# A change to a kernel

A Trainium2 kernel in raw Bass. Each change is traced through the code before it is run; then its result is given, and at the end why.

## The inputs

From the reference program:

~~~python
D_MODEL = 1024
BATCH = 1
SEQ = 1024
DEPTH = 1
DEC_BATCH = 8
DEC_SEQ = 1
PAST_LEN = 1024
PAGE_SIZE = 128
N_ADA = 6
EPS = 1e-6
NEG_INF = -1e30
ROPE_THETA = 500000.0
MLA_HEADS = 8
Q_LORA = 256
KV_LORA = 128
QK_NOPE = 64
QK_ROPE = 32
QK_DIM = QK_NOPE + QK_ROPE
V_HEAD = 64
LAT_DIM = KV_LORA + QK_ROPE
Q_BLOCK = 128
DIL_GROUPS = ((128, 1), (512, 4), (2048, 16))
N_DIL_GROUPS = 3
DIL_HEADS = 4
DIL_HEAD_DIM = 128
ROT_DIM = DIL_HEAD_DIM // 4
PEER_HEADS = 8
N_KEYS = 128
N_EXPERTS = N_KEYS * N_KEYS
PK_DIM = 256
PK_HALF = PK_DIM // 2
PEER_TOPK = 16
PEER_BLOCK = 256
O_KVL = Q_LORA
O_KR = O_KVL + KV_LORA
O_DIL = O_KR + QK_ROPE
O_GATE = O_DIL + 3 * N_DIL_GROUPS * DIL_HEADS * DIL_HEAD_DIM
IN_COLS = O_GATE + 2 * D_MODEL
MLA_OUT = MLA_HEADS * V_HEAD
DIL_OUT = DIL_HEADS * DIL_HEAD_DIM
kernel_name = 'hybrid_mla_dilated_peer_step'
~~~

## The kernel

This version passes the check below. Parts that the changes do not touch are left out, as marked.

~~~python
from contextlib import ExitStack
import concourse.bass as bass
import numpy as np
from concourse import mybir
F32 = mybir.dt.float32
F32R = mybir.dt.float32r
I32 = mybir.dt.int32
U32 = mybir.dt.uint32
ACT = mybir.ActivationFunctionType
ALU = mybir.AluOpType
AX = mybir.AxisListType
P = 128
D = 1024
# ... lines 14 to 20 left out
TILES = [(t * P, P) for t in range(NPR // P)] + [(NPR, NSA)]
# ... lines 22 to 24 left out
QL, KVL, ROPE, NOPE = 256, 128, 32, 64
QK = NOPE + ROPE
LAT = KVL + ROPE
# ... lines 28 to 32 left out
PAGE, NPAGE, PAST = 128, 8, 1024
# ... lines 34 to 49 left out
    def loop(self, i, per, first=0):
        self.base, self.per = self.n, per
# ... lines 52 to 67 left out
def sub_slice(g, b, row0=0):
    first, step = sub_tokens(g, b)
# ... lines 70 to 83 left out
    def sb(name, shape, dt=F32):
        return ctx.enter_context(nc.sbuf_tensor(name, shape, dt))
# ... lines 86 to 120 left out
        ins = pe.matmul(bank[:, 0:CH], c.ones[:, :], sq[:, k, :], start=(k == 0), stop=(k == n - 1))
# ... lines 122 to 131 left out
def stage_ada(c):
    nc, IN = c.nc, c.IN
    SL = 4
    with ExitStack() as ctx:
        sb = lambda name, shape: ctx.enter_context(nc.sbuf_tensor(name, shape, F32))
# ... lines 137 to 146 left out
        with nc.Block() as block:
# ... lines 148 to 165 left out
            def _(dve):
# ... lines 167 to 169 left out
                dve.tensor_tensor(sc[:], sig[:], cT[:], ALU.mult).then_inc(silu, 1)
# ... lines 171 to 186 left out
def stage_norm(c, name, src, n, into=None):
    nc = c.nc
    with ExitStack() as ctx:
        sb = lambda t, shape: ctx.enter_context(nc.sbuf_tensor(f"{name}_{t}", shape, F32))
# ... lines 191 to 195 left out
        s = {t: c.sem(f"{name}_{t}") for t in ("sq", "sum", "root", "inv", "xn", "h", "h_sample")}
# ... lines 197 to 199 left out
        with nc.Block() as block:
# ... lines 201 to 205 left out
            def _(act):
                for k in range(KD):
                    act.wait_ge(x_in[k], 16)
                    if k >= 2:
                        act.wait_ge(s["sum"], k - 1)
                    act.activation(sq[k % 2][:], x[:, k], ACT.Square).then_inc(s["sq"], 1)
                act.wait_ge(s["sum"], KD)
                for i in range(NCH):
                    act.activation(root[:, i * CH:(i + 1) * CH], c.ps[i][:, 0:CH], ACT.Sqrt,
                                   scale=1.0 / D, bias=c.eps[:]).then_inc(s["root"], 1)
                act.wait_ge(s["h_sample"], 1)
                for k in range(KD):
                    act.wait_ge(s["xn"], k + 1)
                    act.activation(h[:, k, 0:NPR], tmp[:, k, 0:NPR], ACT.Identity,
                                   scale=gs[:, k, 0:1], bias=sh[:, k, 0:1]).then_inc(s["h"], 1)
            @block.tensor
            def _(pe):
                for k in range(KD):
# ... lines 224 to 227 left out
                    ins.then_inc(s["sum"], 1)
            @block.vector
            def _(dve):
# ... lines 231 to 241 left out
                dve.tensor_tensor(h[:, :, NPR:TOK], ts, sh[:, :, 1:], ALU.add).then_inc(s["h_sample"], 1)
                for k in range(KD):
                    dve.tensor_tensor(tmp[:, k, 0:NPR], x[:, k, 0:NPR], inv[:, 0:NPR], ALU.mult).then_inc(s["xn"], 1)
# ... lines 245 to 262 left out
    ins = dve.tensor_tensor(out[:, :, RH:2 * RH], t[2], t[3], ALU.add)
# ... lines 264 to 267 left out
def stage_mla_project(c):
    nc, IN, OUT = c.nc, c.IN, c.OUT
    HB = MH // 2
    with ExitStack() as ctx:
        sb = lambda t, shape: ctx.enter_context(nc.sbuf_tensor("mp_" + t, shape, F32))
# ... lines 273 to 294 left out
        A, B, KV, TR, KN, V, X0, X1 = c.ps
# ... lines 296 to 298 left out
        with nc.Block() as block:
# ... lines 300 to 312 left out
            def _(pe):
# ... lines 314 to 342 left out
                def turn_heads(t, x, mm, copied, fin):
                    n = TILES[t][1]
                    pe.wait_ge(fin, t + 1)
                    for half, bank in ((0, X0), (1, X1)):
                        if fin is s["q_fin"]:
                            pe.wait_ge(s["kT_copy"], 2 * t + half + 1)
                        elif t:
                            pe.wait_ge(s["qT_copy"], 2 * t - 1 + half)
# ... lines 351 to 355 left out
                for t, (t0, n) in enumerate(TILES):
# ... lines 357 to 359 left out
                    pe.transpose(TR[:, 0:n], lat[t % 2][0:n, 0:KVL], c.ident[0:n, 0:n]).then_inc(s["tr"], 1)
# ... lines 361 to 371 left out
            def _(act):
# ... lines 373 to 381 left out
                for i in range(NCH):
                    act.wait_ge(s["zsum"], i + 1)
                    act.activation(inv[:, i * CH:(i + 1) * CH], c.ps[6 + i % 2][:, 0:CH], ACT.Sqrt,
                                   scale=1.0 / QL, bias=c.eps[:]).then_inc(s["root"], 1)
                for t, (t0, n) in enumerate(TILES):
                    if t:
                        act.wait_ge(s["qT_mm"], 2 * t)
                    for half, bank in ((0, A), (1, B)):
                        act.wait_ge(s["q_mm"], 2 * t + half + 1)
                        hs = slice(half * HB, (half + 1) * HB)
                        src = bank[0:n, 0:HB * QK].rearrange("p (h d) -> p h d", d=QK)
                        act.activation(qs[0:n, hs, :], src, ACT.Copy).then_inc(s["q_copy"], 1)
# ... lines 394 to 402 left out
                    act.activation(lat[t % 2][0:n, :], KV[0:n, 0:LAT], ACT.Copy).then_inc(s["kv_copy"], 1)
# ... lines 404 to 413 left out
                    act.activation(ckT[:, 0:n], TR[:, 0:n], ACT.Copy).then_inc(s["trc"], 1)
# ... lines 415 to 418 left out
                    act.activation(kf[0:n, :, 0:NOPE], src, ACT.Copy).then_inc(s["kn_copy"], 1)
                    act.activation(ksq[0:n], src, ACT.Square).then_inc(s["kn_copy"], 1)
                    act.wait_ge(s["v_mm"], t + 1)
                    if n == P:
                        act.activation(c.Vm[:, t, :], V[:, :], ACT.Copy).then_inc(s["v_copy"], 1)
# ... lines 424 to 426 left out
                    for half, bank in ((0, X0), (1, X1)):
                        act.wait_ge(s["kT_mm"], 2 * t + half + 1)
                        dst = c.KT[:, :, t0:t0 + n] if n == P else c.KTs
                        act.activation(dst[:, half * HB:(half + 1) * HB, :],
                                       bank[0:QK, :].rearrange("p (h q) -> p h q", q=P)[:, :, 0:n],
                                       ACT.Copy).then_inc(s["kT_copy"], 1)
            @block.vector
            def _(dve):
# ... lines 435 to 445 left out
                for t, (t0, n) in enumerate(TILES):
                    L = lat[t % 2]
                    dve.wait_ge(s["q_copy"], 4 * t + 4)
                    dve.tensor_reduce(ss_q[0:n], qsq[0:n], AX.X, ALU.add).then_inc(s["q_ss"], 1)
# ... lines 450 to 452 left out
                    dve.scalar_tensor_tensor(out=L[0:n, 0:KVL], in0=L[0:n, 0:KVL], scalar=one[0:n, 2:3],
                                             in1=c.rows[0:n, R_KVL:R_KVL + KVL], op0=ALU.mult,
                                             op1=ALU.mult).then_inc(s["lat"], 1)
# ... lines 456 to 464 left out
                    dve.tensor_scalar(ss_k[0:n], ss_k[0:n], one[0:n, 3:4], None, ALU.add).then_inc(s["k_ss"], 1)
# ... lines 466 to 468 left out
                    dve.tensor_tensor(kf[0:n, :, NOPE:QK], krr[0:n].to_broadcast([n, MH, ROPE]),
                                      inv_k[0:n].unsqueeze(2).to_broadcast([n, MH, ROPE]),
                                      ALU.mult).then_inc(s["k_fin"], 1)
                    for half, bank in ((0, X0), (1, X1)):
                        dve.wait_ge(s["qT_mm"], 2 * t + half + 1)
# ... lines 474 to 479 left out
def stage_attention(c, name, heads, width, QT, KT, V, span, finish, normed):
    nc = c.nc
    NT = NPR // P
    units = [(b, h) for b in range(NT) for h in range(heads)]
    U = len(units)
    HW = heads * width
# ... lines 486 to 489 left out
    ends = [max(i for i, g in enumerate(turns) if g[0] == u) + 1 for u in range(U)]
    kd = QT.shape[0]
    with ExitStack() as ctx:
        sb = lambda t, shape: ctx.enter_context(nc.sbuf_tensor(f"{name}_{t}", shape, F32))
# ... lines 494 to 497 left out
        s = {t: c.sem(f"{name}_{t}") for t in "mm nmax exp turn copy pv out tile".split()}
# ... lines 499 to 511 left out
        def values(pe, u):
            b, h = units[u]
            k0, nb, _, _ = span(b)
            pe.wait_ge(s["copy"], ends[u])
# ... lines 516 to 521 left out
        with nc.Block() as block:
            @block.tensor
            def _(pe):
                scores(pe, 0)
                scores(pe, 1)
                for u, (b, h) in enumerate(units):
                    k0, nb, _, _ = span(b)
                    pe.wait_ge(s["exp"], u + 1)
                    for i, (v, j0, n) in enumerate(turns):
                        if v == u:
# ... lines 532 to 536 left out
                            ins.then_inc(s["turn"], 1)
# ... lines 538 to 547 left out
            def _(act):
                def exps(u):
# ... lines 550 to 552 left out
                    if u >= 2:
                        act.wait_ge(s["turn"], ends[u - 2])
                        act.wait_ge(s["exp"], u - 1)
                    ot = o[b % 2]
                    for j in range(0, w, 512):
                        n = min(512, w - j)
                        acc = ot[:, HW + heads + h:HW + heads + h + 1] if j == 0 else rs[:, 2 + u % 2:3 + u % 2]
                        ins = act.activation(prob[u % 2][:, j:j + n], S[u % 2][j // 512][:, 0:n], ACT.Exp,
                                             bias=ot[:, HW + h:HW + h + 1], accum_out=acc)
                    if w > 512:
                        c.astep(act, ins)
                        acc = ot[:, HW + heads + h:HW + heads + h + 1]
# ... lines 565 to 567 left out
                for u, (b, h) in enumerate(units):
                    if u + 1 < U:
                        exps(u + 1)
                    for i, (v, j0, n) in enumerate(turns):
                        if v == u:
                            act.wait_ge(s["turn"], i + 1)
                            if u >= 2:
                                act.wait_ge(s["pv"], u - 1)
                            act.activation(pT[u % 2][:, j0:j0 + n, :],
                                           PT[i % 2][:, 0:n * P].rearrange("p (j q) -> p j q", q=P),
                                           ACT.Copy).then_inc(s["copy"], 1)
# ... lines 579 to 582 left out
            def _(dve):
                def maxima(u):
# ... lines 585 to 590 left out
                    at = (m0 % 4) * P
# ... lines 592 to 633 left out
class TurnOutput:
# ... lines 635 to 645 left out
    def scalar(self, act, b, o, s):
        act.wait_ge(self.used, b + 1)
        act.activation(self.dst[:, :, b * P:(b + 1) * P], self.c.ps[7][:].rearrange("p (k q) -> p k q", q=P),
                       ACT.Copy).then_inc(self.copied, 1)
# ... lines 650 to 657 left out
def stage_mla_sample(c):
    nc, IN = c.nc, c.IN
    R = MH * NSA
# ... lines 661 to 663 left out
    with ExitStack() as ctx:
        sb = lambda t, shape, dt=F32: ctx.enter_context(nc.sbuf_tensor("ms_" + t, shape, dt))
        table = sb("page_table", [1, NSA * NPAGE], I32)
        rows = sb("rows", [P, NSA * NPAGE, LAT])
# ... lines 668 to 670 left out
        diag = sb("diag", [R, NSA])
# ... lines 672 to 693 left out
        with nc.Block() as block:
# ... lines 695 to 705 left out
            def _(pe):
# ... lines 707 to 712 left out
                def turn(q):
                    b, half = divmod(q, 2)
# ... lines 715 to 726 left out
                for q in range(NQ):
                    b, half = divmod(q, 2)
# ... lines 729 to 754 left out
                pe.transpose(c.ps[5][0:NSA, 0:R], sc[:, PAST:PAST + NSA], c.ident[0:R, 0:R]).then_inc(s["pt"], 1)
# ... lines 756 to 770 left out
            def _(act):
                for dst, src in ((w_ukT, "w_ukT"), (w_uk, "w_uk"), (w_uv, "w_uv"), (diag, "diag")):
                    act.dma_start(dst[:], IN[src]).then_inc(s["w_in"], 16)
                def copies(q):
# ... lines 775 to 777 left out
                    act.activation(cT[q % 2][:], c.ps[q % 2][:], ACT.Copy).then_inc(s["trc"], 1)
                    act.activation(krT[q % 2][:], c.ps[2 + q % 2][0:ROPE, :], ACT.Copy).then_inc(s["trc"], 1)
# ... lines 780 to 791 left out
                act.activation(ms[:], ms[:], ACT.Sqrt, scale=1.0 / QK, bias=c.eps[:]).then_inc(s["root"], 1)
                act.wait_ge(s["invt"], 1)
                for i in range(2):
                    act.activation(invT[:, i * 512:(i + 1) * 512], c.ps[i][0:R, :], ACT.Copy).then_inc(s["invc"], 1)
# ... lines 796 to 798 left out
                act.activation(pT[:], c.ps[4][:].rearrange("p (j r) -> p j r", r=R), ACT.Copy).then_inc(s["ptc"], 1)
                act.activation(pTn[:], c.ps[5][0:NSA, 0:R], ACT.Copy).then_inc(s["ptc"], 1)
            @block.vector
            def _(dve):
# ... lines 803 to 805 left out
                dve.tensor_scalar(qg[:], c.QTs[0:NOPE].rearrange("p h b -> p (h b)"), c.gT[0:NOPE, 18:19], None,
                                  ALU.mult).then_inc(s["prep"], 1)
# ... lines 808 to 826 left out
                for b in range(NSA):
                    if b + 1 < NSA:
                        rope_keys(b + 1)
                    for j in range(NPAGE):
                        n = b * NPAGE + j
                        dve.wait_ge(s["sq"], n + 1)
                        dve.tensor_reduce(ms[:, j, :, b], ksq[n % 2][:], AX.X, ALU.add).then_inc(s["red"], 1)
# ... lines 834 to 851 left out
                dve.tensor_scalar(sc[:], sc[:], st[:, 2:3], None, ALU.mult).then_inc(s["norm"], 1)
# ... lines 853 to 863 left out
def stage_dilated_project(c, g, w, wh, wl, sb):
    nc, IN, OUT = c.nc, c.IN, c.OUT
    NB = len(TILES)
    if True:
# ... lines 868 to 887 left out
        def high_parts(act, ch):
# ... lines 889 to 892 left out
            for k in range(KD):
                if g == 0 and ch == 0:
                    act.activation(c.hh[:, k], c.hT[:, k], ACT.Copy).then_inc(s["h_hi"], 1)
                act.activation(wh[:, k], w[ch % 2][:, k], ACT.Copy).then_inc(s["w_hi"], 1)
# ... lines 897 to 903 left out
        with nc.Block() as block:
# ... lines 905 to 911 left out
            def _(sp):
                for v in range(n_norm):
# ... lines 914 to 916 left out
                    for rows, dst in lots:
                        sp.dma_start(dst, z[v % 3][rows].rearrange("p h d -> p (h d)")).then_inc(k_out[v % 3], 16)
# ... lines 919 to 931 left out
            def _(pe):
                def turn(v):
# ... lines 934 to 960 left out
            def _(act):
                def turned(v):
# ... lines 963 to 969 left out
                    act.activation(dst, c.ps[4 + v % 2][:].rearrange("p (h q) -> p h q", q=P)[:, :, 0:n],
                                   ACT.Copy).then_inc(s["trc"], 1)
                high_parts(act, 0)
                for v, (ch, b) in enumerate(units):
# ... lines 974 to 978 left out
                    if ch == 2:
                        dst = c.dV[:, b, :] if b < NB - 1 else c.dvs[:, g, :]
                        act.activation(dst, src, ACT.Copy).then_inc(s["vcopy"], 1)
                    else:
# ... lines 983 to 987 left out
                        act.activation(z[v % 3][0:n], src, ACT.Copy).then_inc(s["zcopy"], 1)
# ... lines 989 to 997 left out
            def _(dve):
                tn = Turn()
                low_parts(dve, 0)
                for v in range(n_norm):
# ... lines 1002 to 1008 left out
                    dve.tensor_reduce(t[0:n, 0], sq[0:n], AX.X, ALU.add).then_inc(s["ss"], 1)
# ... lines 1010 to 1060 left out
def stage_dilated_combine(c):
    nc = c.nc
    W = GW + 2 * DH
    with ExitStack() as ctx:
        sb = lambda t, shape: ctx.enter_context(nc.sbuf_tensor("dc_" + t, shape, F32))
# ... lines 1066 to 1071 left out
        s = {t: c.sem("dc_" + t) for t in "diff exp y turn copy".split()}
        NT = NPR // P
        with nc.Block() as block:
# ... lines 1075 to 1082 left out
            def _(dve):
                for t in range(NT):
# ... lines 1085 to 1097 left out
                    if t >= 2:
                        dve.wait_ge(s["turn"], t - 1)
                    Y = y[t % 2]
                    for g in range(NG):
                        for h in range(DH):
                            cols = slice(h * DE, (h + 1) * DE)
                            if g == 0:
                                ins = dve.tensor_scalar(Y[:, cols], X[:, g, cols], e[:, g, h:h + 1], None, ALU.mult)
                            else:
                                ins = dve.scalar_tensor_tensor(out=Y[:, cols], in0=X[:, g, cols],
                                                               scalar=e[:, g, h:h + 1], in1=Y[:, cols],
                                                               op0=ALU.mult, op1=ALU.add)
# ... lines 1110 to 1113 left out
            def _(act):
                for t in range(NT):
                    act.wait_ge(s["diff"], t + 1)
                    act.activation(e[:], e[:], ACT.Exp).then_inc(s["exp"], 1)
                    act.wait_ge(s["turn"], t + 1)
                    act.activation(c.o_dilT[:, :, t * P:(t + 1) * P],
                                   c.ps[t % 2][:].rearrange("p (k q) -> p k q", q=P), ACT.Copy).then_inc(s["copy"], 1)
            @block.tensor
            def _(pe):
                for t in range(NT):
# ... lines 1124 to 1126 left out
                    for k in range(GW // P):
                        ins = pe.transpose(c.ps[t % 2][:, k * P:(k + 1) * P], y[t % 2][:, k * P:(k + 1) * P],
                                           c.ident[:, :])
                    ins.then_inc(s["turn"], 1)
def stage_dilated_sample(c):
    nc, IN = c.nc, c.IN
    R = DH * NSA
    KROWS = [128, 128, 64]
    with ExitStack() as ctx:
        sb = lambda t, shape, dt=F32: ctx.enter_context(nc.sbuf_tensor("ds_" + t, shape, dt))
        kv = [sb(f"kv{i}", [P, 2, 2 * GW]) for i in range(3)]
        V = [sb(f"v{g}", [P, NSA, GW]) for g in range(NG)]
# ... lines 1139 to 1141 left out
        diag = sb("diag", [R, NSA])
# ... lines 1143 to 1146 left out
        s = {t: c.sem("ds_" + t) for t in "diag zero kT t new fill nmax exp norm pt ptc out qz vv".split()}
        kv_in = [c.sem(f"ds_kv_in{i}") for i in range(3)]
        pairs = [(g, b) for g in range(NG) for b in range(0, NSA, 2)]
        with nc.Block() as block:
            @block.sync
            def _(sp):
                sp.dma_start(diag[:], IN["diag"][0:R]).then_inc(s["diag"], 16)
# ... lines 1154 to 1166 left out
            def _(act):
                for i, (g, b) in enumerate(pairs):
                    n = KROWS[g]
                    act.wait_ge(kv_in[i % 3], 32 * (i // 3 + 1))
                    act.activation(V[g][0:n, b:b + 2, :], kv[i % 3][0:n, :, GW:], ACT.Copy).then_inc(s["vv"], 1)
# ... lines 1172 to 1174 left out
                act.activation(pT[:], c.ps[2][:, 0:NG * R].rearrange("p (g r) -> p g r", r=R), ACT.Copy)\
                   .then_inc(s["ptc"], 1)
                act.activation(pTn[:], c.ps[3][0:NSA, 0:NG * R].rearrange("p (g r) -> p g r", r=R), ACT.Copy)\
                   .then_inc(s["ptc"], 1)
            @block.vector
            def _(dve):
# ... lines 1181 to 1185 left out
                for i, (g, b) in enumerate(pairs):
# ... lines 1187 to 1189 left out
                    c.vstep(dve, dve.tensor_tensor(q, kv[i % 3][0:n, :, 0:GW], q, ALU.mult))
                    dve.tensor_reduce(sT[0:n, g, :, b:b + 2], q.rearrange("p b (h e) -> p h b e", e=DE),
                                      AX.X, ALU.add).then_inc(s["kT"], 1)
                dve.wait_ge(s["new"], 1)
                dve.wait_ge(s["diag"], 16)
                dve.tensor_copy(sc[:, :, 0:P], c.ps[0][0:R, 0:NG * P].rearrange("p (g k) -> p g k", k=P))
                c.vstep(dve, dve.tensor_tensor(
                    sc[:, :, P:], c.ps[1][0:R, 0:NG * NSA].rearrange("p (g k) -> p g k", k=NSA),
                    diag[:].unsqueeze(1).to_broadcast([R, NG, NSA]), ALU.add))
# ... lines 1199 to 1202 left out
                dve.tensor_scalar(sc[:], sc[:], st[:, 2:3], None, ALU.mult).then_inc(s["norm"], 1)
# ... lines 1204 to 1206 left out
            def _(pe):
                pe.wait_ge(s["qz"], 1)
                pe.wait_ge(s["kT"], len(pairs))
                for g in range(NG):
                    pe.transpose(c.ps[0][0:R, g * P:(g + 1) * P], sT[:, g].rearrange("p h b -> p (h b)"), c.ident[:, :])
# ... lines 1212 to 1217 left out
                for g in range(NG):
                    pe.transpose(c.ps[2][:, g * R:(g + 1) * R], sc[:, g, 0:P], c.ident[0:R, 0:R])
                for g in range(NG):
                    ins = pe.transpose(c.ps[3][0:NSA, g * R:(g + 1) * R], sc[:, g, P:P + NSA], c.ident[0:R, 0:R])
# ... lines 1222 to 1236 left out
def stage_mix(c):
    nc, IN = c.nc, c.IN
    KO = GW // P
    with ExitStack() as ctx:
        sb = lambda t, shape, dt=F32: ctx.enter_context(nc.sbuf_tensor("mx_" + t, shape, dt))
# ... lines 1242 to 1251 left out
        s = {n: c.sem("mx_" + n) for n in "w_hi w_lo mm sig y y_hi y_lo out_mm out stored".split()}
# ... lines 1253 to 1258 left out
        def w_high(act, n):
            act.wait_ge(w_in[n % 2], 64 * (n // 2 + 1) if n < KD else 64 * (KD // 2) + 16 * ((n - KD) // 2 + 1))
            act.activation(wh[n % 2][:, used(n)], w[n % 2][:, used(n)], ACT.Copy).then_inc(s["w_hi"], 1)
# ... lines 1262 to 1267 left out
        with nc.Block() as block:
# ... lines 1269 to 1290 left out
            def _(pe):
                for u, (m, i) in enumerate(units):
# ... lines 1293 to 1298 left out
                    for n, (src, at) in enumerate(((c.o_mlaT, 0), (c.o_dilT, KO))):
                        for k in range(KO):
                            pe.matmul(bank[2 + n][:, 0:CH], wb[m % 2][:, at + k, :], src[:, k, cols],
# ... lines 1302 to 1322 left out
            def _(act):
# ... lines 1324 to 1335 left out
                for k in range(KD):
                    act.activation(y_parts[0][:, k], y[:, k], ACT.Copy).then_inc(s["y_hi"], 1)
# ... lines 1338 to 1340 left out
            def _(dve):
                w_low(dve, 0)
                w_low(dve, 1)
                for u, (m, i) in enumerate(units):
                    dve.wait_ge(s["sig"], u + 1)
                    for n in range(2):
                        ins = dve.tensor_tensor(t[u % 2][:, n], sg[u % 2][:, n], c.ps[4 * (u % 2) + 2 + n][:, 0:CH],
                                                ALU.mult)
                    c.vstep(dve, ins)
                    dve.tensor_tensor(y[:, m, i * CH:(i + 1) * CH], t[u % 2][:, 0], t[u % 2][:, 1], ALU.add)\
# ... lines 1351 to 1358 left out
                for u, (m, i) in enumerate(units):
# ... lines 1360 to 1364 left out
                    ins = dve.scalar_tensor_tensor(out=x[:, m, a:e], in0=ps[:, 0:e - a], scalar=gate1[:, m, 0:1],
                                                   in1=x[:, m, a:e], op0=ALU.mult, op1=ALU.add)
                    if i == NCH - 1:
                        c.vstep(dve, dve.tensor_tensor(ts[:, m], ps[:, e - a:CH], gate1[:, m, 1:], ALU.mult))
                        ins = dve.tensor_tensor(x[:, m, NPR:TOK], x[:, m, NPR:TOK], ts[:, m], ALU.add)
# ... lines 1370 to 1372 left out
class Picks:
    def __init__(self, c, ctx):
        sb = lambda t, shape, dt=F32: ctx.enter_context(c.nc.sbuf_tensor("pk_" + t, shape, dt))
# ... lines 1376 to 1390 left out
    def best_pairs(self, dve, t, half):
        c, n = self.c, TILES[t][1]
        HH = PH // 2
        hs = slice(half * HH, (half + 1) * HH)
        C, rest, best, besti = self.cand, self.rest, self.best[:, hs], self.besti[:, hs]
        four = [n, HH, TOPK, TOPK]
        c.vstep(dve, dve.tensor_tensor(C[0:n].rearrange("p h (a b) -> p h a b", b=TOPK),
                                       c.top[0:n, t, hs, 0].unsqueeze(3).to_broadcast(four),
                                       c.top[0:n, t, hs, 1].unsqueeze(2).to_broadcast(four), ALU.add))
# ... lines 1400 to 1412 left out
    def indices(self, dve, t, half):
        c, n = self.c, TILES[t][1]
        HH = PH // 2
        hs = slice(half * HH, (half + 1) * HH)
# ... lines 1417 to 1422 left out
        for j in range(2):
# ... lines 1424 to 1426 left out
            c.vstep(dve, dve.tensor_tensor(
                self.eq[0:n], self.eq[0:n], self.topf[0:n, :, j].unsqueeze(2).to_broadcast(four), ALU.mult))
            c.vstep(dve, dve.tensor_reduce(self.axes[0:n, j, hs], self.eq[0:n], AX.X, ALU.add))
# ... lines 1430 to 1439 left out
    def finish(self, dve, t):
        c, n = self.c, TILES[t][1]
        dve.wait_ge(self.exp, t + 1)
        c.vstep(dve, dve.tensor_reduce(self.st[0:n, 0], self.best[0:n], AX.X, ALU.add))
        c.vstep(dve, dve.reciprocal(self.st[0:n, 1], self.st[0:n, 0]))
        c.vstep(dve, dve.tensor_tensor(self.gate[t % 2][0:n].rearrange("p (h k) -> p h k", k=TOPK), self.best[0:n],
                                       self.st[0:n, 1].unsqueeze(2).to_broadcast([n, PH, TOPK]), ALU.mult))
        a = self.axes[0:n].rearrange("p j h k -> p j (h k)")
        dve.scalar_tensor_tensor(out=self.expert[t % 2][0:n], in0=a[:, 0], scalar=float(NK), in1=a[:, 1],
                                 op0=ALU.mult, op1=ALU.add).then_inc(self.done, 1)
        dve.wait_ge(self.done, t + 1)
def stage_ffn(c):
    nc, IN, OUT = c.nc, c.IN, c.OUT
    HP = 2 * PH
    NT = len(TILES)
    LAST = NT - 1
# ... lines 1456 to 1459 left out
    G, RB = 2, 5
    RS = G * RB
    DB = 3
    PER = PH * TOPK // G
    TAILB = PH * TOPK * NSA // P // G
    batches = [(t, b) for t in range(NT) for b in range(TAILB if t == LAST else PER)]
    first = [batches.index((t, 0)) for t in range(NT)] + [len(batches)]
    UNITS = KD * HP
    with ExitStack() as ctx:
        sb = lambda t, shape, dt=F32: ctx.enter_context(nc.sbuf_tensor("ff_" + t, shape, dt))
        pk = Picks(c, ctx)
        w = [sb(f"w{i}", [P, KD, P]) for i in range(2)]
        keys = sb("keysT", [P, HP, NK])
        qT = [sb(f"qT{i}", [P, 2 * CL]) for i in range(2)]
        sc = sb("sc", [P, len(LATE), NK])
        sc2 = sb("sc_rest", [P, len(LATE), NK])
        rows = [sb(f"rows{i}", [P, 2 * D]) for i in range(RS)]
        h_row = [sb(f"h_row{i}", [P, D]) for i in range(2)]
        h_tail = c.h2[0:NSA, 0, 0:D]
# ... lines 1479 to 1486 stand in the diff
        ownerT = sb("ownerT", [P, NSA])
        pick_t = sb("pick_tail", [P, TAILB * G], U32)
        gate_t = sb("gate_tail", [P, TAILB * G])
# ... lines 1490 to 1496 stand in the diff
            return (b * G + r) // RS + 1
        def unit(t, b):
            return t * PER + b
        def top16(dve, part, tiles, hp):
            T = lambda t, a: c.top[0:TILES[t][1], t, hp // 2, hp % 2, a:a + 8]
            I = lambda t, a: c.topi[0:TILES[t][1], t, hp // 2, hp % 2, a:a + 8]
            for i, t in enumerate(tiles):
                n = TILES[t][1]
                if part == 0:
                    ins = dve.max(T(t, 0), sc[0:n, i])
                elif part == 1:
                    dve.max_index(I(t, 0), T(t, 0), sc[0:n, i])
                    ins = dve.match_replace(sc2[0:n, i], T(t, 0), sc[0:n, i], NEG)
                elif part == 2:
                    ins = dve.max(T(t, 8), sc2[0:n, i])
                else:
                    ins = dve.max_index(I(t, 8), T(t, 8), sc2[0:n, i])
            ins.then_inc(s["top"], 1)
        with nc.Block() as block:
            @block.sync
            def _(sp):
# ... lines 1518 to 1525 left out
                sp.dma_start(ownerT[:], IN["ownerT"]).then_inc(s["small_in"], 16)
                for t, (t0, n) in enumerate(TILES):
                    if t == LAST:
# ... lines 1529 to 1532 left out
                        for dst, src in ((pick_t, "tail_pick"), (gate_t, "tail_gate")):
                            sp.dma_start(dst[:], c.dram[src].rearrange("t (s g) -> (t s) g", g=TAILB * G))\
# ... lines 1535 to 1540 left out
                        sp.dma_start(x1[:, :, 0:n], c.dram["x1_dram"][:, :, t0:t0 + n]).then_inc(s["x_in"], 16)
                sp.wait_ge(s["y"], NT)
                sp.dma_start(OUT["yT"][:, :, NPR:TOK], x1[:, :, 0:NSA]).then_inc(s["stored"], 16)
                sp.wait_ge(s["stored"], 16 * NT)
            @block.gpsimd
            def _(pool):
                for B, (t, b) in enumerate(batches):
                    if b == 0 and t < LAST:
                        pool.wait_ge(pk.done, t + 1)
                    elif b == 0:
# ... lines 1551 to 1556 stand in the diff
                        at = picks[:, b * G + j:b * G + j + 1]
                        pool.indirect_dma_start(out=rows[r][:, :], out_offset=None, in_=IN["uv"][:, :],
                                                in_offset=bass.IndirectOffsetOnAxis(ap=at, axis=0))\
                            .then_inc(rows_in[r], 16)
            @block.vector
            def _(dve):
                for hp in range(HP):
                    dve.wait_ge(s["sc_copy"], hp + 1)
                    for part in range(4):
                        top16(dve, part, range(EARLY), hp)
                        dve.wait_ge(s["top"], hp * 4 + part + 1)
                for half in range(2):
                    pk.best_pairs(dve, 0, half)
                    pk.indices(dve, 0, half)
                pk.differences(dve, 0)
                pk.finish(dve, 0)
                def add_out(t):
                    n = TILES[t][1]
                    dve.wait_ge(s["turn"], t + 1)
                    dve.wait_ge(s["x_in"], 16 * (t + 1))
                    src = T.rearrange("p a (m q) -> p (a m) q", q=P)[:, :, 0:n]
                    if t == LAST:
                        c.vstep(dve, dve.tensor_tensor(ts[:], src, gate2[:, :, 1:], ALU.mult))
                        ins = dve.tensor_tensor(x1[:, :, 0:n], x1[:, :, 0:n], ts[:], ALU.add)
                    else:
                        for f in range(KD):
# ... lines 1583 to 1588 stand in the diff
                    for j in range(G):
                        r = B % RB * G + j
                        dve.wait_ge(rows_in[r], 16 * uses(B, j))
# ... lines 1592 to 1597 stand in the diff
                            dve.wait_ge(s["sc_copy"], HP + hp + 1)
                        else:
                            dve.wait_ge(s["top"], (HP + hp) * 4 + part - 2)
                        top16(dve, part - 2, LATE, hp)
                    if t < LAST:
                        if b in (20, 28):
                            pk.best_pairs(dve, t + 1, (b - 20) // 8)
                        if b in (24, 32):
                            pk.indices(dve, t + 1, (b - 24) // 8)
                        if b == 34:
                            pk.differences(dve, t + 1)
                        if b == 40:
# ... lines 1610 to 1615 stand in the diff
            def _(act):
                def queries(n, width, chunks):
                    if n >= 2:
                        act.wait_ge(s["sc_mm"], n - 1)
                    act.wait_ge(s["q_mm"], n + 1)
                    for i in range(chunks):
                        ins = act.activation(qT[n % 2][:, i * width:(i + 1) * width], Q[:, i, 0:width], ACT.Copy)
                    ins.then_inc(s["q_copy"], 1)
                def scores(n, tiles):
# ... lines 1625 to 1628 left out
                    for i in range(0, full, 4):
                        m = min(4, full - i)
                        ins = act.activation(sc[:, i:i + m],
                                             S[:, i // 4, 0:m * NK].rearrange("p (t k) -> p t k", k=NK), ACT.Copy)
                    if full < len(tiles):
                        ins = act.activation(sc[0:NSA, full], S[0:NSA, 1, NK:2 * NK], ACT.Copy)
                    ins.then_inc(s["sc_copy"], 1)
                def h_copy(t):
                    act.wait_ge(s["h_mm"], t + 1)
                    ins = act.activation(h_row[t % 2][:].rearrange("p (a q) -> p a q", a=2), T, ACT.Copy)
                    ins.then_inc(s["h_copy"], 1)
                def weights(B):
                    t, b = batches[B]
                    g = gate_t if t == LAST else pk.gate[t % 2]
                    base = ownerT if t == LAST else c.ident
                    width = NSA if t == LAST else P
                    act.wait_ge(s["dot"], B + 1)
                    act.activation(act_of[:, B % RB], dots[:, B % RB], ACT.Gelu).then_inc(s["gelu"], 1)
                    if t == LAST and b == 0:
                        act.wait_ge(s["small_in"], 32)
                    act.wait_ge(s["gelu"], B + 1)
                    for j in range(G):
                        ins = act.activation(a[:, B % RB, j:j + 1], act_of[:, B % RB, j:j + 1], ACT.Copy,
                                             scale=g[:, b * G + j:b * G + j + 1])
                    ins.then_inc(s["a"], 1)
# ... lines 1654 to 1663 stand in the diff
                        queries(hp + 1, NE, 1)
                    scores(hp, range(EARLY))
                h_copy(0)
                h_copy(1)
                pk.exps(act, 0)
                for B, (t, b) in enumerate(batches):
                    weights(B)
                    hp, part = divmod(unit(t, b), KD)
                    if part == KD - 1 and hp < HP:
# ... lines 1673 to 1675 left out
                    if b == 36 and t < LAST:
                        pk.exps(act, t + 1)
                    if b == 0 and t:
                        act.wait_ge(s["sum"], first[t])
                        if t >= 2:
                            act.wait_ge(s["turn"], t - 1)
                        act.activation(out[:].rearrange("p (a q) -> p a q", a=2), A, ACT.Copy).then_inc(s["out"], 1)
                    if b == 24 and t == LAST - 1:
                        act.wait_ge(s["ht"], 1)
                        act.activation(h_tail.rearrange("p (a q) -> p a q", a=2), T[0:NSA], ACT.Copy)\
                           .then_inc(s["htc"], 1)
                    if b == 28 and 1 <= t < LAST:
                        h_copy(t + 1)
                act.wait_ge(s["sum"], len(batches))
                act.wait_ge(s["turn"], LAST)
                act.activation(out[0:NSA].rearrange("p (a q) -> p a q", a=2), A[0:NSA], ACT.Copy).then_inc(s["out"], 1)
            @block.tensor
            def _(pe):
# ... lines 1694 to 1703 left out
                def h_rows(t):
                    t0 = TILES[t][0]
                    if t == 1:
                        pe.wait_ge(s["h_copy"], 1)
                    elif t >= 2:
                        pe.wait_ge(s["y"], t - 1)
                    if t == LAST:
                        pe.wait_ge(s["htc"], 1)
                        for half in range(2):
                            ins = pe.matmul(T[:, half], owner[:], h_tail[:, half * 512:(half + 1) * 512],
                                            start=True, stop=True)
                    else:
                        for m in range(KD):
                            ins = pe.transpose(T[:, m // 4, (m % 4) * P:(m % 4 + 1) * P], c.h2[:, m, t0:t0 + P],
                                               c.ident[:, :])
                    ins.then_inc(s["h_mm"], 1)
                def turn_out(t):
                    n = TILES[t][1]
                    pe.wait_ge(s["out"], t + 1)
# ... lines 1723 to 1731 stand in the diff
                    if n:
                        pe.wait_ge(s["q_copy"], n)
                    for k in range(KD):
                        ins = pe.matmul(Q[:, 0, 0:NE], w[n % 2][:, k, :], c.h2[:, k, 0:NE], start=(k == 0),
                                        stop=(k == KD - 1))
                    ins.then_inc(s["q_mm"], 1)
                def late_queries(n, k):
                    if k == 0:
                        pe.wait_ge(w_in[n % 2], 16 * (n // 2 + 1))
# ... lines 1741 to 1752 left out
                h_rows(0)
                h_rows(1)
                for B, (t, b) in enumerate(batches):
                    n = TILES[t][1]
                    hp, k = divmod(unit(t, b), KD)
                    if hp < HP:
                        late_queries(HP + hp, k)
                    if k == 0 and 1 <= hp <= HP:
                        scores(HP + hp - 1, LATE)
# ... lines 1762 to 1773 stand in the diff
                    if b == 20 and t == LAST - 1:
                        pe.wait_ge(s["y"], t)
                        pe.wait_ge(s["small_in"], 32)
                        for m in range(KD):
                            ins = pe.transpose(T[0:NSA, m // 4, (m % 4) * P:(m % 4 + 1) * P], c.h2[:, m, NPR:TOK],
                                               c.ident[:, :])
                        ins.then_inc(s["ht"], 1)
                    if b == 26 and 1 <= t < LAST:
                        h_rows(t + 1)
                turn_out(LAST - 1)
                turn_out(LAST)
def build_program(nc, IN, OUT, upto=99, dbg=None):
    with ExitStack() as ctx:
# ... lines 1787 to 1789 left out
        c.ident, c.ones, c.iota = right_side(c, late, dict(ident=[P, P], ones=[P, P], iota=[P, NK]))
        with ExitStack() as outs, ExitStack() as early:
            c.silu_c, c.b_adaT, c.rows, c.rot, c.masks, c.QTs, c.KTs, c.lat_s = right_side(c, early, dict(
                silu_c=[P, KD, 1 + NSA], b_adaT=[P, ADA * KD], rows=[P, ROWG], rot=[P, NG + 1, len(TILES), 2 * RH], masks=[P, 3, P],
                QTs=[QK, MH, NSA], KTs=[QK, MH, NSA], lat_s=[NSA, LAT]))
            c.hT_life = early.enter_context(ExitStack())
            c.hT, = right_side(c, c.hT_life, dict(hT=[P, KD, TOK]))
# ... lines 1797 to 1838 left out
        c.h2, c.top = (ctx.enter_context(nc.sbuf_tensor(n, shape, F32)) for n, shape in
# ... lines 1840 to 1858 left out
def angles(pos, half):
    inv = (np.float32(THETA) ** (-np.arange(half, dtype=np.float32) / np.float32(half))).astype(np.float32)
    ang = pos.astype(np.float32)[:, None] * inv[None]
    return np.cos(ang), np.sin(ang)
OUTS = dict(yT=(P, KD, TOK), latent_prompt=(NPR, LAT), latent_sample=(NSA, LAT))
# ... lines 1864 to 1866 left out
def lay_out(x):
    a = {k: np.asarray(v) for k, v in x.items()}
    w = {k: a[k][0] for k in a if a[k].shape[:1] == (1,) and k not in ("x_prompt", "c_prompt")}
    col = lambda v: v.reshape(-1, P).T
    fm = lambda t: np.ascontiguousarray(t.T.reshape(KD, P, -1).transpose(1, 0, 2))
# ... lines 1872 to 1881 left out
    out["ident"] = np.eye(P, dtype=np.float32)
# ... lines 1883 to 1897 left out
    at = np.arange(P) // (P // NSA) == np.arange(NSA)[:, None]
    out["owner"], out["ownerT"] = at.astype(np.float32), at.T.astype(np.float32)
# ... lines 1900 to 1917 left out
    out["diag"] = np.where(hb % NSA == np.arange(NSA)[None], 0, NEG).astype(np.float32)
    out["masks"] = np.stack([prev, causal, pair], 1).astype(np.float32)
    return {k: np.ascontiguousarray(v) for k, v in out.items()}
def kernel(**inputs):
# ... lines 1922 to 1931 left out
    y = r["yT"].transpose(2, 1, 0).reshape(TOK, D)
    dil = [r[f"dil{g}_prompt"].reshape(1, 1, -1, 2, DH, DE) for g in range(NG)]
    dil += [r[f"dil{g}_sample"].reshape(1, NSA, 1, 2, DH, DE) for g in range(NG)]
    return (y[0:NPR].reshape(1, NPR, D), y[NPR:].reshape(NSA, 1, D), r["latent_prompt"].reshape(1, 1, NPR, LAT),
            r["latent_sample"].reshape(1, NSA, 1, LAT), *dil)
~~~

## The check

Each version is built for the chip and then run in the instruction-level simulator with its race detector on. The run must end, and the outputs must be finite and agree with the reference within bounds. A version can fail by a data race, a semaphore race, a deadlock, NaN or inf, wrong values, a read of memory that it has not written, or a refusal by the build. The simulator fills memory that was never written with NaN and refuses most reads of bytes that still belong to an earlier tile. The race detector takes semaphore waits and drains, with what follows from them, as order. Queue order serves between TensorE's matmuls and transposes, except in the row-tile case below; on another engine it does not order a compute instruction's write after an earlier compute instruction's read, whatever the distance. It also counts as data races, when nothing orders them, two engines on one PSUM bank and 32-partition quadrant, reads included; two matmuls from different row tiles of one tiling mode into one bank and quadrant; and two Pool instructions in which different Q7 cores both read or both write the same 16 partitions, the cores being counted from each operand's start partition. A wait on an engine's compute instruction covers its earlier compute instructions. Most reads of SBUF or PSUM bytes last written under another tensor's name are refused, padding included.

## Change 1, to the kernel above

~~~diff
--- before.py
+++ after.py
@@ -1479,8 +1479,9 @@
         dots = sb("dots", [P, RB, G])
         act_of = sb("gelu", [P, RB, G])
         a = sb("a", [P, RB, G])
-        diag = sb("diag", [P, DB, G, P])
+        diag = sb("diag", [P, DB, P])
         out = sb("out", [P, D])
+        acc = [sb(f"acc{i}", [P, D]) for i in range(2)]
         x1 = sb("x1", [P, KD, P])
         ts = sb("tail_y", [P, KD, NSA])
         owner = sb("owner", [NSA, P])
@@ -1490,7 +1491,7 @@
         rows_in = [c.sem(f"ff_rows_in{i}") for i in range(RS)]
         w_in = [c.sem(f"ff_w_in{i}") for i in range(2)]
         s = {n: c.sem("ff_" + n) for n in ("keys_in q_mm q_copy sc_mm sc_copy top small_in x_in stored tail_out tail_in "
-                                           "ht htc h_mm h_copy dot gelu a diag sum out turn y").split()}
+                                           "ht htc h_mm h_copy dot gelu a diag sum vsum out turn y").split()}
         Q, S, A, T = c.psum[:, 0:2], c.psum[:, 2:4], c.psum[:, 4:6], c.psum[:, 6:8]
         gate2 = c.mod[:, 5]
         def uses(b, r):
@@ -1551,6 +1552,7 @@
                         pool.wait_ge(s["tail_in"], 32)
                     if B >= RB:
                         pool.wait_ge(s["sum"], B - RB + 1)
+                        pool.wait_ge(s["vsum"], B - RB + 1)
                     picks = pick_t if t == LAST else pk.expert[t % 2]
                     for j in range(G):
                         r = B % RB * G + j
@@ -1583,6 +1585,20 @@
                             ins = dve.scalar_tensor_tensor(out=x1[:, f, :], in0=src[:, f], scalar=gate2[:, f, 0:1],
                                                            in1=x1[:, f, :], op0=ALU.mult, op1=ALU.add)
                     ins.then_inc(s["y"], 1)
+                def sums(B):
+                    t, b = batches[B]
+                    r = B % RB * G + 1
+                    v, weight = rows[r][:, D:2 * D], a[:, B % RB, 1:2]
+                    dve.wait_ge(s["a"], B + 1)
+                    if b == 0:
+                        if t >= 2:
+                            dve.wait_ge(s["turn"], t - 1)
+                        ins = dve.tensor_scalar(acc[t % 2][:], v, weight, None, ALU.mult)
+                    else:
+                        dve.wait_ge(s["vsum"], B)
+                        ins = dve.scalar_tensor_tensor(out=acc[t % 2][:], in0=v, scalar=weight, in1=acc[t % 2][:], op0=ALU.mult,
+                                                       op1=ALU.add)
+                    ins.then_inc(s["vsum"], 1)
                 for B, (t, b) in enumerate(batches):
                     if b == 0:
                         dve.wait_ge(s["h_copy"], t + 1)
@@ -1592,6 +1608,8 @@
                         ins = dve.tensor_tensor_reduce(rows[r][:, 0:D], rows[r][:, 0:D], h_row[t % 2][:], 1.0, 0.0,
                                                        ALU.mult, ALU.add, dots[:, B % RB, j:j + 1])
                     ins.then_inc(s["dot"], 1)
+                    if B:
+                        sums(B - 1)
                     hp, part = divmod(unit(t, b) - KD, KD)
                     if 0 <= hp < HP and 2 <= part < 6:
                         if part == 2:
@@ -1610,6 +1628,7 @@
                             pk.finish(dve, t + 1)
                         if b == 12 and t:
                             add_out(t - 1)
+                sums(len(batches) - 1)
                 add_out(LAST - 1)
                 add_out(LAST)
             @block.scalar
@@ -1654,10 +1673,8 @@
                     act.wait_ge(s["a"], B + 1)
                     if B >= DB:
                         act.wait_ge(s["sum"], B - DB + 1)
-                    for j in range(G):
-                        ins = act.activation(diag[:, B % DB, j, 0:width], base[:, 0:width], ACT.Copy,
-                                             scale=a[:, B % RB, j:j + 1])
-                    ins.then_inc(s["diag"], 1)
+                    act.activation(diag[:, B % DB, 0:width], base[:, 0:width], ACT.Copy, scale=a[:, B % RB, 0:1])\
+                       .then_inc(s["diag"], 1)
                 queries(0, NE, 1)
                 for hp in range(HP):
                     if hp + 1 < HP:
@@ -1723,9 +1740,12 @@
                     pe.wait_ge(s["h_copy"], min(t + 2, NT))
                     if t:
                         pe.wait_ge(s["y"], t)
+                    pe.wait_ge(s["vsum"], first[t + 1])
+                    turned = c.ident if t < LAST else ownerT
                     for m in range(KD):
-                        ins = pe.transpose(T[:, m // 4, (m % 4) * P:(m % 4) * P + n], out[0:n, m * P:(m + 1) * P],
-                                           c.ident[0:n, 0:n])
+                        at = T[:, m // 4, (m % 4) * P:(m % 4) * P + n]
+                        pe.matmul(at, out[0:n, m * P:(m + 1) * P], c.ident[0:n, 0:n], start=True, stop=False)
+                        ins = pe.matmul(at, acc[t % 2][:, m * P:(m + 1) * P], turned[:, 0:n], start=False, stop=True)
                     ins.then_inc(s["turn"], 1)
                 def queries(n):
                     pe.wait_ge(w_in[n % 2], 16 * (n // 2 + 1))
@@ -1762,12 +1782,11 @@
                     pe.wait_ge(s["diag"], B + 1)
                     if b == 0 and t:
                         pe.wait_ge(s["out"], t)
-                    for j in range(G):
-                        r = B % RB * G + j
-                        ends = dict(start=(b == 0 and j == 0), stop=(B + 1 == first[t + 1] and j == G - 1))
-                        for half in range(2):
-                            ins = pe.matmul(A[0:n, half, :], diag[:, B % DB, j, 0:n],
-                                            rows[r][:, D + half * 512:D + (half + 1) * 512], **ends)
+                    r = B % RB * G
+                    for half in range(2):
+                        ins = pe.matmul(A[0:n, half, :], diag[:, B % DB, 0:n],
+                                        rows[r][:, D + half * 512:D + (half + 1) * 512], start=(b == 0),
+                                        stop=(B + 1 == first[t + 1]))
                     ins.then_inc(s["sum"], 1)
                     if b == 4 and 1 <= t < LAST:
                         turn_out(t - 1)
~~~

### Trace

1. The hunks, in order.
- `diag` loses its G axis ([P, DB, P]); two `acc` tensors of [P, D] appear.
- Semaphore `vsum` is added.
- Pool also waits on `vsum` before refilling `rows`.
- DVE gets `sums(B)`, which reads the second row's value half and `a[:, B % RB, 1:2]`, and writes `acc[t % 2]`.
- `sums(B - 1)` follows each dot; one call follows the loop.
- ACT builds one diagonal from `a[..., 0:1]`.
- PE's `turn_out` replaces each transpose by two accumulating matmuls into T.
- PE's batch sum into A uses only row `B % RB * G`.

2. Sizes: KD = 8, NT = 9, LAST = 8, PER = 128/2 = 64, TAILB = 128·8/128/2 = 4. Batches number 516; `first` = 0, 64, ..., 512, 516.

3. Space: `diag` goes from 3·2·128·4 = 3072 bytes to 1536, and `acc` adds 8192, so growth is 6656 bytes per partition. `rows` alone holds 81920. The widths of `Picks`, `CL`, `LATE` and the outer tensors are in left-out lines, so no total can be formed. A residual build risk remains.

4. Is `acc` written before it is read? At B = 0, b = 0, `tensor_scalar` writes all 128 partitions and 1024 columns of acc[0] without reading it. At B = 1 the multiply-add reads it after `dve.wait_ge(s["vsum"], 1)`, met by that write. B = 63 waits 63. B = 64 starts acc[1] fresh. The tail, B = 512, starts acc[0] over all partitions. Every wait equals the count left by the preceding call, so the same-engine read-after-write is closed by a semaphore.

5. Can tile t overwrite `acc[t % 2]` while PE still reads it? At t = 2, b = 0, DVE waits `turn` ≥ 1, which `turn_out(0)` raises on its last matmul. That function had waited `vsum` ≥ 64, so the wait also orders the old DVE reads and writes. At t = 8 it waits `turn` ≥ 7, from `turn_out(6)`. Closed.

6. `a` hazards. `sums(B)` waits `a` ≥ B + 1; the increment sits on the second of ACT's two writes, and a wait covers earlier ones. ACT rewrites the slot at B + 5 after `act.wait_ge(s["dot"], B + 6)`; on DVE the dot of B + 5 stands after `sums(B + 3)`, hence after `sums(B)`. The read is covered.

7. `rows` hazards. For B = 0, DVE reads rows[1] and PE reads rows[0]. Pool at B = 5 waits `sum` ≥ 1 and `vsum` ≥ 1 before refilling both. DVE had waited `rows_in` for both rows before the dot; PE gets there through dot, gelu, a and diag. At B = 515 Pool waits 511 on both. The dot's in-place write touches only columns 0:D, whereas `v` is D:2D.

8. Could the new tight coupling deadlock? DVE iteration B now needs ACT's weights(B - 1), which needs dot B, already issued, and the end of ACT's tail in iteration B - 2. ACT's diagonal there needs `sum` three batches back, a PE sum from weights already made. Pool at B needs DVE's `sums(B - 5)`, issued in iteration B - 4. No cycle closes there.

9. The special trips. ACT at b = 0 of t waits `sum` ≥ first[t], whose diagonals precede it, and `turn` ≥ t - 1, from PE at b = 4 of tile t - 1. PE at b = 4 of t runs `turn_out(t - 1)`, waiting `vsum` ≥ first[t]: for t = 1 that is 64, raised in DVE's iteration 64. That iteration needs `h_copy` ≥ 2 and the pool's expert rows, whose picks are ready from b = 40 of the earlier tile. DVE's `add_out` at b = 12 waits for PE's b = 4. ACT at b = 24 of tile 7 waits `ht`, PE's b = 20, which waits `y` ≥ 7 from DVE's b = 12. ACT's exps at 36 precedes DVE's finish at 40, and the late score copy is needed by DVE only at part 2. The exact ACT lines for it are left out, but printed PE scores at k = 0 fit.

10. The end. DVE issues `sums(515)`, then `add_out(7)` waits `turn` ≥ 8. PE's `turn_out(7)` needs `out` ≥ 8, `h_copy` ≥ 9, `y` ≥ 7 and `vsum` ≥ 512; all are raised earlier. `turn_out(8)` needs `y` ≥ 8 from `add_out(7)`, `out` ≥ 9, and `vsum` ≥ 516. ACT's last copy waits `turn` ≥ 8. The sequence ends.

11. Does accumulation in T hold? Four m blocks share a bank. The Trainium skill's PSUM page says a starting matmul clears the bank's written bits but not its data. Each m issues start, then its add, before the next m starts, so a later clear only affects closed groups. The add finds its own columns' bits set. Transposes formerly cleared the same bits.

12. Values. For a full tile, `out.T @ I` plus `acc.T @ I` is the first-row sum plus the second-row sum, transposed. For the tail, the first term is out[0:8] transposed; the second, `acc.T @ ownerT`, gives [128 features, 8 tokens], summing the 16 partitions of each token. That matches the old tail diagonal built from `ownerT`. Per-partition weights do not mix tokens. A's `start=(b == 0)` and stop at first[t + 1] bracket each tile in both banks.

13. Row tiles: in the tail, a K = 8 matmul is followed by a K = 128 one on the same output. Both start at row 0; these are not two different row tiles of one tiling mode, and the TensorE page states matmuls complete in program order. Does PE see `ownerT`? It waited `small_in` ≥ 32 at b = 20 of tile 7, the count ACT uses for it too.

14. T sharing is otherwise unchanged: `h_copy` and `y` waits precede the writes, `turn` the DVE read. DVE operands are SBUF, starting at partition 0, float32, with a [P, 1] scalar. `vsum` has one incrementing engine, so no foreign increment can meet its waits.

15. Forecast: no printed line yields a race, cycle or wrong sum. The riskiest access is the reuse of `acc[t % 2]` at b = 0, closed by `dve.wait_ge(s["turn"], t - 1)` with PE's `vsum` wait behind it. The unseen SBUF total is the remaining doubt; a pass is expected.

Verdict before the run: it passes the check (chance of passing: 83 in 100).

### Result

The version passed the check. It also gave the right result on a Trainium2 chip.

## Why change 1 passed

A near version deadlocked:

~~~text
DeadlockException: Deadlock detected!
simulate(): machine quiescent with 48 timeline(s) still parked — deadlock:
  core 0 I-15682: parked on SemWait { wait: SyncWait { sync_type: semaphore, id: 118, ant_name: Some("ff_q_mm"), wait_mode: sem_ge_imm, wait_value: Some(25), wait_reg: None }, receive_overhead_ns: 0 }
  core 0 I-16285: parked on SemWait { wait: SyncWait { sync_type: semaphore, id: 137, ant_name: Some("ff_vsum"), wait_mode: sem_ge_imm, wait_value: Some(65), wait_reg: None }, receive_overhead_ns: 8 }
[cut]
~~~

From that version to this one:

~~~diff
--- before.py
+++ after.py
@@ -1482,5 +1482,5 @@
         diag = sb("diag", [P, DB, P])
         out = sb("out", [P, D])
-        acc = sb("acc", [P, D])
+        acc = [sb(f"acc{i}", [P, D]) for i in range(2)]
         x1 = sb("x1", [P, KD, P])
         ts = sb("tail_y", [P, KD, NSA])
@@ -1592,10 +1592,10 @@
                     dve.wait_ge(s["a"], B + 1)
                     if b == 0:
-                        if t:
-                            dve.wait_ge(s["turn"], t)
-                        ins = dve.tensor_scalar(acc[:], v, weight, None, ALU.mult)
+                        if t >= 2:
+                            dve.wait_ge(s["turn"], t - 1)
+                        ins = dve.tensor_scalar(acc[t % 2][:], v, weight, None, ALU.mult)
                     else:
                         dve.wait_ge(s["vsum"], B)
-                        ins = dve.scalar_tensor_tensor(out=acc[:], in0=v, scalar=weight, in1=acc[:], op0=ALU.mult,
+                        ins = dve.scalar_tensor_tensor(out=acc[t % 2][:], in0=v, scalar=weight, in1=acc[t % 2][:], op0=ALU.mult,
                                                        op1=ALU.add)
                     ins.then_inc(s["vsum"], 1)
@@ -1746,5 +1746,5 @@
                         at = T[:, m // 4, (m % 4) * P:(m % 4) * P + n]
                         pe.matmul(at, out[0:n, m * P:(m + 1) * P], c.ident[0:n, 0:n], start=True, stop=False)
-                        ins = pe.matmul(at, acc[:, m * P:(m + 1) * P], turned[:, 0:n], start=False, stop=True)
+                        ins = pe.matmul(at, acc[t % 2][:, m * P:(m + 1) * P], turned[:, 0:n], start=False, stop=True)
                     ins.then_inc(s["turn"], 1)
                 def queries(n):
~~~

DVE's wait at the start of each tile's `acc` is where this could most easily have broken. PE reads the sum of tile t - 1 only in `turn_out(t - 1)`, called at `if b == 4 and 1 <= t < LAST`, four batches into the next tile; for the last two tiles the call stands after the loop.

With one `acc`, the near version's `sums(64)` waits `turn` ≥ 1 in DVE's iteration 65. That count comes from `turn_out(0)` at PE's batch 68, which first needs `diag` ≥ 69, hence `dot` 69, hence DVE's iteration 68. This cycle follows from the code.

The message fits. `ff_vsum` ≥ 65 is the wait of Pool at batch 69, where `B - RB + 1` is 65, and also of DVE in `sums(65)`, which stands behind the `turn` wait; `sums(64)` would have raised that count. `ff_q_mm` ≥ 25 matches SP's `sp.wait_ge(s["q_mm"], n - 1)` at n = 26, before a load of `w`, though that wait is in left-out lines; PE's `late_queries(24, k)` runs over batches 64 to 71, and PE does not get that far. The list is cut before any `turn` wait appears.

Two `acc` tensors and `dve.wait_ge(s["turn"], t - 1)` keep it right. `sums(128)` needs `turn` ≥ 1, raised at batch 68; `sums(512)` needs 7, raised at batch 452. The wait still protects PE's reads, because tile t reuses the buffer of tile t - 2, which `turn_out(t - 2)` read.

The trace in hindsight. The forecast was right. Steps 5 and 9 decided it: step 5 matched each reuse of `acc[t % 2]` with a `turn` count, and step 9 placed the `turn_out` calls at `b == 4` of the following tile. Step 8's lag count covers the steady loop.

The counts 516, 6656 and 81920 bytes, and the waits 64, 512 and 516, recompute.

Step 3's space total, step 9's late score copy and step 13's `small_in` count rested partly on left-out lines. The pass settles that the build finds the space and that the simulator run ends without a race; the separate chip result settles that the values are right on trn2.

To carry over. When a sum moves to an engine that also feeds the consumer's loop, find the batch at which the consumer releases the accumulator, and check that the reuse wait does not block the batches leading there; here that takes two buffers and a wait one tile older.
